# A change to a kernel

A Trainium2 kernel in raw Bass. Each change is traced through the code before it is run; then its result is given, and at the end why.

## The inputs

From the reference program:

~~~python
D_MODEL = 1024
BATCH = 1
SEQ = 512
DEPTH = 1
DEC_BATCH = 8
DEC_SEQ = 1
PAST_LEN = 4096
PAGE_SIZE = 128
D_A = D_MODEL
D_B = D_MODEL
D_C = D_MODEL
K_A = 3
K_B = 31
CHUNK = 128
C_GROUPS = 8
C_HEAD = D_C // C_GROUPS
N_BRANCH = 3
SPLIT_WIDTHS = (D_A, D_A, D_A, D_B, D_B, D_C, D_C, N_BRANCH * D_MODEL)
D_IN_TOTAL = 3 * D_A + 2 * D_B + 2 * D_C + N_BRANCH * D_MODEL
N_EXPERTS = 16
N_EXPERT_GROUPS = 4
EXPERTS_PER_GROUP = N_EXPERTS // N_EXPERT_GROUPS
TOP_K = 2
D_EXPERT = D_MODEL // 2
ALPHA = (2 * DEPTH) ** 0.25
BETA = (8 * DEPTH) ** -0.25
LN_EPS = 1e-5
kernel_name = 'parallel_conv_chunkmlp_moe_decode_step'
_drawn_inputs = setup_inputs
def setup_inputs(seed: int = 0) -> dict:
    key = jax.random.key(seed)
    ks = iter(jax.random.split(key, 40))
    f32 = jnp.float32
    def nrm(shape, scale):
        return jax.random.normal(next(ks), shape, f32) * scale
    return {
        'x_prompt': nrm((BATCH, SEQ, D_MODEL), 1.0),
        'x_sample': nrm((DEC_BATCH, DEC_SEQ, D_MODEL), 1.0),
        'state_conv_a': nrm((DEPTH, DEC_BATCH, K_A - 1, D_A), 1.0),
        'state_conv_b': nrm((DEPTH, DEC_BATCH, K_B - 1, D_B), 1.0),
        'w_in': nrm((DEPTH, D_MODEL, D_IN_TOTAL), D_MODEL ** -0.5),
        'conv_a_w': nrm((DEPTH, K_A, D_A), K_A ** -0.5),
        'w_a_out': nrm((DEPTH, D_A, D_MODEL), BETA * D_A ** -0.5),
        'conv_b_w': nrm((DEPTH, K_B, D_B), K_B ** -0.5),
        'conv_b_bias': nrm((DEPTH, D_B), 0.02),
        'norm_b_g': 1.0 + nrm((DEPTH, D_B), 0.1),
        'norm_b_b': nrm((DEPTH, D_B), 0.02),
        'w_b_out': nrm((DEPTH, D_B, D_MODEL), BETA * D_B ** -0.5),
        'v_norm_g': 1.0 + nrm((DEPTH, D_C), 0.1),
        'v_norm_b': nrm((DEPTH, D_C), 0.02),
        'w_spatial': nrm((DEPTH, C_GROUPS, CHUNK, CHUNK), CHUNK ** -0.5),
        'b_spatial': 1.0 + nrm((DEPTH, C_GROUPS, CHUNK), 0.1),
        'w_c_out': nrm((DEPTH, D_C, D_MODEL), BETA * D_C ** -0.5),
        'w_o': nrm((DEPTH, D_MODEL, D_MODEL), BETA * D_MODEL ** -0.5),
        'ln1_g': 1.0 + nrm((DEPTH, D_MODEL), 0.1),
        'ln1_b': nrm((DEPTH, D_MODEL), 0.02),
        'router_w': nrm((D_MODEL, N_EXPERTS), D_MODEL ** -0.5),
        'router_b': nrm((N_EXPERTS,), 0.01),
        'expert_w_gate': nrm((DEPTH, N_EXPERTS, D_MODEL, D_EXPERT), D_MODEL ** -0.5),
        'expert_w_up': nrm((DEPTH, N_EXPERTS, D_MODEL, D_EXPERT), D_MODEL ** -0.5),
        'expert_w_down': nrm((DEPTH, N_EXPERTS, D_EXPERT, D_MODEL), BETA * D_EXPERT ** -0.5),
        'ln2_g': 1.0 + nrm((DEPTH, D_MODEL), 0.1),
        'ln2_b': nrm((DEPTH, D_MODEL), 0.02),
    }
def setup_inputs(seed=0):
    import zlib
    import numpy as np
    out = dict(_drawn_inputs(seed))
    spreads = {}
    factors = {'norm_b_b': 8.0, 'v_norm_b': 2.778, 'ln2_b': 2.816, 'conv_b_bias': 3.829}
    for name, (base, spread) in spreads.items():
        noise = np.random.default_rng([zlib.crc32(name.encode()), seed]).standard_normal(out[name].shape)
        drawn = base * np.exp(spread * noise) if base else spread * noise
        out[name] = __import__('jax').numpy.asarray(drawn.astype(out[name].dtype))
    for name, factor in factors.items():
        out[name] = (out[name] * factor).astype(out[name].dtype)
    return out
~~~

## The kernel

This version passes the check below. Parts that the changes do not touch are left out, as marked.

~~~python
from contextlib import ExitStack, nullcontext
import concourse.bass as bass
from concourse import mybir
F32 = mybir.dt.float32
F32R = mybir.dt.float32r
BF16 = mybir.dt.bfloat16
I32 = mybir.dt.int32
ALU = mybir.AluOpType
ACT = mybir.ActivationFunctionType
AX = mybir.AxisListType
P = 128
D = 1024
KB = D // P
TP, TS = 512, 8
T = TP + TS
HALF = T // 2
NTB = 5
# ... lines 18 to 51 left out
class Tally:
# ... lines 53 to 60 left out
    def wait(self, lag=0):
        self.eng.wait_ge(self.sem, self.value(lag))
# ... lines 63 to 72 left out
def build(nc, x_prompt, x_sample, state_conv_a, state_conv_b, w_in, conv_a_w, w_a_out, conv_b_w, conv_b_bias,
# ... lines 74 to 86 left out
    with ExitStack() as ctx:
# ... lines 88 to 99 left out
        def sb(name, shape, dt=F32):
            size = 1
            for n in shape[1:]:
                size *= n
            region(name, size * (2 if dt == BF16 else 4))
            return place(name, name, shape, dt)
# ... lines 106 to 136 left out
        y_a = place("y_a", "X_HI", [P, NTB, D])
        h_back = place("h_back", "X_HI", [P, NTB, D], plus=NTB * D * 4)
        ln2_rows = place("ln2_rows", "X_HI", [P, 2, D], plus=2 * NTB * D * 4)
        y_b = place("y_b", "Q_HI", [P, NTB, D])
        CS = D // (P // TS)
        sy_a, sy_b, sh_back = y_a[:, 4, 0:CS], y_b[:, 4, 0:CS], h_back[:, 4, 0:CS]
# ... lines 143 to 163 left out
        eps_t = sb("eps_t", [P, 2])
# ... lines 165 to 189 left out
        s_wa, s_wb = s_max, s_sum
# ... lines 191 to 208 left out
        w_mean = sb("w_mean", [P, KB])
        rw_b = place("rw_b", "acc_b", [P, KB, E])
# ... lines 211 to 217 stand in the diff
        pr = [ctx.enter_context(nc.psum_tensor(f"pr{i}", [P, 2, 512], F32)) for i in range(2)]
        work = [ctx.enter_context(nc.psum_tensor(f"work{i}", [P, 2, 512], F32)) for i in range(2)]
# ... lines 220 to 255 left out
        slots_ready = sem("slots_ready")
# ... lines 257 to 260 left out
        added = sem("added")
        more_posm = sem("more_posm")
        y_a_in, y_b_in = [sem(f"y_a_in{b}") for b in range(NTB)], [sem(f"y_b_in{b}") for b in range(NTB)]
        partial_ready = sem("partial_ready")
        y_read = sem("y_read")
        var_ready, std2_ready, fin_ready = (sem(n) for n in ("var_ready", "std2_ready", "fin_ready"))
        fin_out = [sem("fin_out0"), sem("fin_out1")]
        ln_in, end_mm, end_dve, end_act = sem("ln_in"), sem("end_mm"), sem("end_dve"), sem("end_act")
# ... lines 269 to 281 left out
        first, further = Pass("first_"), Pass("more_")
# ... lines 283 to 293 left out
        def further_passes(eng):
            eng.wait_ge(count_ready, 1)
            return eng.value_load(count_i[0:1, 0:1], min_val=0, max_val=T)
# ... lines 297 to 306 left out
        plain_s = lambda t: t.rearrange("p (x i) -> p i x", i=2)
        paired_s = lambda t: t.rearrange("p (i x) -> p i x", i=2)
# ... lines 309 to 314 stand in the diff
            return ring[:, RING_AT[slots or ("last" if last else kind + "0" if opening else kind)][i]]
        def before_chunk(ps, kind, i, t, last=False, second=False):
# ... lines 317 to 328 left out
        def _(sp):
# ... lines 330 to 385 left out
            def load_back():
# ... lines 387 to 390 left out
                for i, row in enumerate((ln2_g, ln2_b)):
                    sp.dma_start(ln2_rows[:, i, :], row[0].partition_broadcast(P)).then_inc(ln_in, 16)
# ... lines 393 to 395 left out
            def expert_pass(ps, row0, n0):
                def step(e, m, i2, expert):
# ... lines 398 to 400 left out
                    if m == E - 1 and ps is first:
# ... lines 402 to 429 left out
            expert_load(first, 1, TURN[1], "down")
            expert_load(first, 2, TURN[2], "down")
# ... lines 432 to 444 stand in the diff
                sp.wait_ge(first.half_stored, 32)
                sp.wait_ge(partial_ready, NTB - 1)
                for b in range(4):
                    sp.wait_ge(y_b_in[b], 16)
                sp.wait_ge(end_mm, 6)
# ... lines 450 to 465 left out
            sp.wait_ge(fin_out[0], 64)
            sp.wait_ge(fin_out[1], 32)
# ... lines 468 to 470 left out
        def _(pool):
            chain = Tally(pool, pool_chain)
            pool.sem_inc(w_split, 4)
            chain.inc(pool.memset(ident[:], 0.0))
            chain.wait()
# ... lines 476 to 478 left out
            pool.memset(eps_t[:, 1:2], EPS / ALPHA ** 2)
            pool.memset(eps_t[:, 0:1], EPS).then_inc(const_ready, 1)
# ... lines 481 to 491 left out
            chain.inc(pool.memset(tri[:], 1.0))
            pool.memset(ones_b[:], 1.0)
            chain.wait()
# ... lines 495 to 523 left out
            def expert_pass(ps, n0):
                gather(ps, 0, n0)
                def step(e, m, i2, expert):
                    t = e + n0
                    if m == 0 and ps is first:
# ... lines 529 to 537 left out
            chain.inc(pool.memset(spread[:], 1.0))
            chain.wait()
            chain.inc(pool.affine_select(out=spread[:], in_=spread[:], compare_op=ALU.is_ge, fill=0.0, base=0,
                                         pattern=[[1, P]], channel_multiplier=-rows_of))
            chain.wait()
            pool.affine_select(out=spread[:], in_=spread[:], compare_op=ALU.is_ge, fill=0.0, base=rows_of - 1,
                               pattern=[[-1, P]], channel_multiplier=rows_of)
            chain.inc(pool.memset(block_mean[:], 1.0 / D))
            chain.wait()
            chain.inc(pool.affine_select(out=block_mean[:].rearrange("p (s c) -> p s c", c=rows_of), in_=block_mean[:].rearrange("p (s c) -> p s c", c=rows_of),
                                         compare_op=ALU.is_ge, fill=0.0, base=0, pattern=[[-rows_of, TS], [0, rows_of]], channel_multiplier=1))
            chain.wait()
# ... lines 550 to 559 left out
            pool.wait_ge(slots_ready, 3)
            pool.wait_ge(first.stored, 16 * (EARLY + 1))
            pool.wait_ge(first.done["down"], (E - 1) * CH)
            fetch(y_a, slot_early, y_a_in, y_rows[0:EARLY * C, :])
            pool.wait_ge(slots_ready, 4)
            pool.wait_ge(first.stored, 16 * E)
            fetch(y_b, slot_ready, y_b_in, y_rows[0:(E - 1) * C, :], (0, 1))
            pool.wait_ge(end_dve, 3)
            fetch_samples(sy_a, 0, y_a_in, y_rows[0:EARLY * C, :])
# ... lines 569 to 575 stand in the diff
                pool.wait_ge(first.half_stored, 32)
                fetch_samples(sy_b, 2, y_b_in, y_rows[0:E * C, :])
                add_rows()
            with pool.Else():
# ... lines 580 to 586 left out
                fetch(y_a, slot_a, y_a_in, y_rows)
                fetch_samples(sy_a, 1, y_a_in, y_rows)
                fetch(y_b, slot_b, y_b_in, y_rows)
                fetch_samples(sy_b, 2, y_b_in, y_rows)
                add_rows()
        @block.scalar
        def _(act):
            act.sem_inc(evacuated, 2)
            def round_w(slot, use, n):
                act.wait_ge(raw_in[slot], use * 16 + 16)
                act.wait_ge(proj_done, n + 1)
                for h in range(2):
                    k = slice(h * KB // 2, (h + 1) * KB // 2)
                    act.activation(w_hi[:, slot, k], raw[:, slot, k], ACT.Copy).then_inc(w_rounded, 1)
            def evacuate(n, src, out, func=ACT.Copy):
# ... lines 602 to 606 left out
            act.activation(x_hi[:, :, TP:T], pr[1][:, 0, 0:KB * TS].rearrange("p (k s) -> p k s", s=TS), ACT.Copy).then_inc(x_rounded, 1)
            for b in range(4):
# ... lines 609 to 611 left out
                act.activation(x_hi[:, :, b * P:(b + 1) * P], x_tile[b][:].rearrange("p h (k t) -> p (h k) t", t=P), ACT.Copy).then_inc(x_rounded, 1)
            def next_w(s, use, n):
                round_w(1 - s, use if s == 0 else use + 1, n + 1)
            def late_load(r):
# ... lines 616 to 619 left out
                if r == 3:
                    with nc.allow_non_contiguous_dma(reason="one weight per group"):
# ... lines 622 to 626 left out
            def column_block(j, with_loads=False):
                for r, (out, func, g) in enumerate(((halves(ev[0][:]), ACT.Sigmoid, 1), (halves(ev[1][:]), ACT.Copy, 1),
                                                    (None, ACT.Copy, 0), (halves(ev[2][:]), ACT.Copy, 2),
                                                    (halves(ev[3][:]), ACT.Copy, 2), (halves(ev[4][:]), ACT.Copy, 3))):
# ... lines 631 to 634 left out
                    if out is None:
# ... lines 636 to 644 left out
            def round_wo(i):
                act.wait_ge(proj_done, N_WO + i + 1)
                for h in range(2):
                    k = slice(h * KB // 2, (h + 1) * KB // 2)
                    act.wait_ge(wo_centred, KB // 2 * (h + 1))
                    act.activation(w_hi[:, i % 2, k], wo[h][:, :, i * P:(i + 1) * P], ACT.Copy).then_inc(w_rounded, 1)
            def gate_pairs(n0, m0, count, with_b=False, last=False, between=None):
# ... lines 652 to 654 left out
                with (nullcontext(0) if last or between else act.Fori(0, count // 2)) as i:
                    for b in range(2):
                        mm = i * 2 + (m0 + b)
                        for s in range(2):
# ... lines 659 to 665 left out
                            evacuate(n, pr[s], halves(ev[2 * b + s][:]), ACT.Copy if s else ACT.Sigmoid)
# ... lines 667 to 678 left out
            def root(name, k):
# ... lines 680 to 682 left out
                act.activation(halves(std[:]), work[TILE[name]][:, :, 0:HALF], ACT.Sqrt, bias=eps_t[:, 0:1]).then_inc(std_ready, 1)
            def spread_mean():
# ... lines 685 to 687 left out
                act.activation(x_spread[:], rep(x_sum[:], 2, P), ACT.Copy, scale=ALPHA / D).then_inc(x_rounded, 1)
# ... lines 689 to 692 left out
            act.activation(x_mean[:, 0:TP], work[TILE["meanX"]][:, 0, :], ACT.Copy).then_inc(x_mean_ready, 1)
            act.activation(x_mean[:, TP:T], work[TILE["meanX"]][:, 1, 0:TS], ACT.Copy).then_inc(x_mean_ready, 1)
            for c in range(4):
                act.wait_ge(round_done, DONE[f"vt{c}"])
                act.activation(vt[:, c, :].rearrange("p (h t) -> p h t", h=2), work[TILE[f"vt{c}"]][:], ACT.Copy).then_inc(vt_ready, 1)
            act.wait_ge(round_done, DONE["tails"])
            act.activation(tails[:].rearrange("p (h t) -> p h t", h=2), work[TILE["tails"]][0:N_TAIL], ACT.Copy).then_inc(tails_ready, 1)
# ... lines 700 to 709 left out
            act.activation(agg[0:1, 0, 0:1], eps_t[0:1, 0:1], ACT.Sqrt)
            for i in range(KB):
# ... lines 712 to 714 left out
                act.activation(ev[i % 4][:], m[:, i, :], ACT.Square).then_inc(sq_ready, 1)
                act.wait_ge(sq_ready, i + 1)
                act.activation(m[:, i, :], m[:, i, :], ACT.Copy, scale=par[:, i * NROWS + R_L1G:i * NROWS + R_L1G + 1]).then_inc(zg_ready, 1)
            def rounded_parts(ps, kind, s, use, t, free=(), last=False, chunks=range(CH), opening=False, second=False, slots=None):
                act.wait_ge(ps.landed[kind][s], use * 16 + 16)
                for i in chunks:
                    if i not in free:
                        act.wait_ge(*before_chunk(ps, "up" if slots == "up" else kind, i, t + (1 if slots == "up" else 0), last or slots == "down", second))
                    act.activation(rounded(kind, i, last, opening, slots), chunk(kind, s, i), ACT.Copy).then_inc(ps.hi[kind], 1)
            act.wait_ge(var_logits_mm, 1)
            tok_sq = pr[1][:, 0, 0:2 * NTB].rearrange("p (b c) -> p b c", c=2)
            act.activation(r_tok[:, 0:4].unsqueeze(2), tok_sq[:, 0:4, 0:1], ACT.Sqrt, bias=eps_t[:, 0:1]).then_inc(tok_std, 1)
            act.activation(r_tok[0:TS, 4:5].unsqueeze(2), tok_sq[0:TS, 4:5, 0:1], ACT.Sqrt, bias=eps_t[0:TS, 0:1]).then_inc(tok_std, 1)
            act.wait_ge(tok_std, 2)
            act.activation(agg[0:1, 0, 1:2], eps_t[0:1, 0:1], ACT.Exp)
# ... lines 730 to 732 left out
            act.activation(lg[0:E, :].rearrange("p (h t) -> p h t", h=2), pr[0][0:E, :, 0:HALF], ACT.Copy).then_inc(lg_ready, 1)
            act.wait_ge(logits_ready, 1)
            act.activation(probs[:], probs[:], ACT.Exp).then_inc(exp_ready, 1)
            def u_in_last(ps, t, part):
                act.wait_ge(ps.u_turned, t * 2 + 1 + part)
                act.activation(u_hi_last[:, part * FB // 2:(part + 1) * FB // 2].rearrange("p f t -> p (f t)"),
                               pr[1][:, 0, part * FB // 2 * C:(part + 1) * FB // 2 * C], ACT.Copy).then_inc(ps.u_hi_ready, 1)
            def tokens_in(ps, m, t):
                act.wait_ge(ps.turned, t + 2)
                act.activation(hs_hi[:, m % 2].rearrange("p (h k) t -> p h (k t)", h=2), work[0][:, :, 0:KB // 2 * C], ACT.Copy).then_inc(ps.hs_hi_ready, 1)
            def u_in(ps, t):
                act.wait_ge(ps.u_turned, t * 2 + 2)
                act.activation(u_hi[:].rearrange("p f t -> p (f t)"), pr[1][:, 0, 0:FB * C], ACT.Copy).then_inc(ps.u_hi_ready, 2)
            def rows_out(ps, t):
                act.wait_ge(ps.done["down"], t * CH + 2 * CH)
                act.wait_ge(ps.stored, t * 16 + 16)
                act.activation(y_out[:].rearrange("p (h n) -> p h n", h=2), work[1][0:C], ACT.Copy).then_inc(ps.y_ready, 1)
            def last_gate_in(ps, t):
                act.wait_ge(ps.ids_ready, t + 2)
                act.activation(gate_parts[:], pr[1][0:C, 1, 2:5], ACT.Copy, accum_out=last_gate[:]).then_inc(ps.half_ready, 1)
            def last_rows_out(ps, t, q, row0):
                x = E - 1
# ... lines 755 to 760 stand in the diff
                for h in range(2):
                    if ps is first:
                        act.wait_ge(end_dve, 4 + h)
                    act.wait_ge(ps.done["down"], t * CH + CH + 2 * (h + 1))
# ... lines 765 to 774 stand in the diff
            def gate_silu(ps, t):
                act.wait_ge(ps.done["gate"], t * CH + CH)
                act.wait_ge(ps.u_ready, t * 2 + 2)
                act.activation(silu[:], pr[0][0:C, 0, :], ACT.Silu).then_inc(ps.silu_ready, 1)
            def expert_pass(ps, n0, uses, q, row0):
                if ps is further:
# ... lines 781 to 822 left out
                if ps is first:
                    act.wait_ge(end_mm, 1)
                    act.activation(share[:], pr[1][0:C, 1, :], ACT.Copy).then_inc(end_act, 1)
# ... lines 826 to 830 left out
            act.sem_inc(first.y_ready, 1)
            act.wait_ge(h_stored, 16 * NTB)
# ... lines 833 to 865 stand in the diff
                act.activation(r_tok[0:1, 0:1], eps_t[0:1, 0:1], ACT.Sqrt)
                normalised()
            with act.If(n_max < C + 1):
# ... lines 869 to 877 left out
        def _(pe):
# ... lines 879 to 916 left out
            def project(slot, n, hi, lo, wait_free=True, ready=None):
                if wait_free:
                    pe.wait_ge(evacuated, n + 1)
                for k in range(KB):
                    if k % (KB // 2) == 0:
                        pe.wait_ge(w_split, n * 2 + (5 + k // (KB // 2)))
                    if ready is not None:
                        pe.wait_ge(ready, k + 1)
                    for w, x in ((w_hi, hi), (w_hi, lo), (w_lo, hi)):
                        for h in range(2):
                            mm = pe.matmul(pr[slot][:, h, 0:HALF], w[:, slot, k, :], x[:, k, h * HALF:(h + 1) * HALF],
                                           start=(k == 0 and w is w_hi and x is hi), stop=(k == KB - 1 and w is w_lo))
# ... lines 929 to 934 left out
            def project_first():
                for h in range(2):
                    pe.wait_ge(x_split, 4 + h)
                    for k in range(KB):
                        if h == 0 and k % (KB // 2) == 0:
                            pe.wait_ge(w_split, 5 + k // (KB // 2))
                        for w, x in ((w_hi, x_hi), (w_hi, x_lo), (w_lo, x_hi)):
                            mm = pe.matmul(pr[0][:, h, 0:HALF], w[:, 0, k, :], x[:, k, h * HALF:(h + 1) * HALF],
                                           start=(k == 0 and w is w_hi and x is x_hi), stop=(k == KB - 1 and w is w_lo))
# ... lines 944 to 1079 left out
            def product(ps, kind, s, t, hi, lo, out, halves, last=False, chunks=range(CH), lo_waits=False, opening=False, slots=None):
                k_of = CW // (halves * 512)
                for i in chunks:
                    pe.wait_ge(ps.lo_dve[kind], t * CH + (i + 1))
                    w_lo_i, w_hi_i = chunk(kind, s, i, w_e_lo), rounded(kind, i, last, opening, slots)
                    if lo_waits and i == 0:
                        for kk in range(k_of):
                            cols = slice(kk * 512, (kk + 1) * 512)
# ... lines 1088 to 1094 left out
                    for kk in range(k_of):
                        k = i * k_of + kk
                        for h in range(halves):
                            cols = slice(kk * 512 * halves + h * 512, kk * 512 * halves + (h + 1) * 512)
# ... lines 1099 to 1107 left out
            def up_last(ps, t, part, x_hi_t, x_lo_t, chunks=range(CH)):
                k_of = CW // 512
                for i in chunks:
# ... lines 1111 to 1113 left out
                    for kk in range(k_of):
                        k = i * k_of + kk
                        cols = slice(kk * 512 + part * 256, kk * 512 + (part + 1) * 256)
                        for x, w in ((x_hi_t, w_hi_i), (x_hi_t, w_lo_i), (x_lo_t, w_hi_i)):
                            mm = pe.matmul(pr[0][0:C, 1 - part, 0:256], x[:, k, :], w[:, cols], start=(k == 0 and x is x_hi_t and w is w_hi_i),
                                           stop=(k == KB - 1 and x is x_lo_t))
                    if (part, i) in ((0, 3), (1, 0), (1, 1), (1, 3)):
                        mm.then_inc(ps.done["up"], 1)
            def down_last(ps, t, h, part):
                for k in range(part * CH // 2, (part + 1) * CH // 2):
# ... lines 1124 to 1126 left out
                    cols = slice(h * 512, (h + 1) * 512)
                    w_lo_k, w_hi_k = chunk("down", 0, k, w_e_lo), rounded("down", k, True)
                    for x, w in ((u_hi_last, w_hi_k), (u_hi_last, w_lo_k), (u_lo_last, w_hi_k)):
                        mm = pe.matmul(work[0][0:C, h, :], x[:, k, :], w[:, cols], start=(k == 0 and x is u_hi_last and w is w_hi_k),
                                       stop=(k == CH - 1 and x is u_lo_last))
# ... lines 1132 to 1145 left out
            def expert_pass(ps, n0):
                find_ids(ps, n0)
                find_ids(ps, n0 + 1)
                if ps is first:
                    keep_busy(18)
                turn(ps, n0)
                if ps is first:
                    keep_busy(8)
                def step(e, m, i2, expert):
# ... lines 1155 to 1161 left out
                    if m == E - 1:
# ... lines 1163 to 1168 left out
                        if ps is first:
# ... lines 1170 to 1172 left out
                            mm.then_inc(end_mm, 1)
# ... lines 1174 to 1183 left out
                    if m < 15:
                        turn(ps, t + 1, second=ps is first and m == 0, late=0 if ps is first else 16)
# ... lines 1186 to 1190 left out
                if ps is first:
                    pe.wait_ge(const_ready, 6)
                    pe.wait_ge(end_dve, 2)
                    pe.wait_ge(end_act, 1)
                    pe.matmul(pr[1][:, 1, 8:13], spread[:], s_own[:], start=True, stop=True).then_inc(end_mm, 1)
# ... lines 1196 to 1200 left out
                if ps is first:
                    share_last()
            def share_last():
                def others(b, begin=True):
                    for h in range(2):
                        pe.matmul(z_tile[b][:, h, :], ident[:], y_a[:, b, h * D // 2:(h + 1) * D // 2], start=begin, stop=False)
                def own(b, h):
                    n = slice(b * P, (b + 1) * P)
                    cols = slice(h * D // 2, (h + 1) * D // 2)
                    for y in (y_last_hi, y_last_lo):
                        mm = pe.matmul(z_tile[b][:, h, :], share[:, n], y[:, cols], start=b == 0 and y is y_last_hi, stop=y is y_last_lo)
                    return mm
# ... lines 1213 to 1236 stand in the diff
            expert_pass(first, 0)
            def sample_means():
                pe.wait_ge(end_dve, 6)
                pe.matmul(pr[0][:, 0, 2 * CS:2 * CS + 1], block_mean[:], s_agg[:, 0:1], start=True, stop=True).then_inc(end_mm, 1)
                pe.wait_ge(end_act, 7)
                pe.matmul(pr[0][:, 0, 2 * CS + 2:2 * CS + 3], block_mean[:], s_agg[:, 2:3], start=True, stop=True).then_inc(end_mm, 1)
            n_max = further_passes(pe)
            with pe.If(n_max > C):
# ... lines 1245 to 1256 left out
        def _(dve):
            chain = Tally(dve, dve_chain)
            last = [chain]
            def do(ins, tally=chain):
                tally.inc(ins)
                last[0] = tally
            def settle():
                last[0].wait()
# ... lines 1265 to 1270 left out
            to_logits, to_mb, to_count, to_slots = (Tally(dve, s) for s in (logits_ready, mb_ready, count_ready, slots_ready))
            to_var, to_fin = (Tally(dve, s) for s in (var_ready, fin_ready))
# ... lines 1273 to 1293 left out
            for i in range(2):
                dve.wait_ge(round_done, DONE[f"sb{i}"])
                for q in range(2):
                    do(dve.tensor_copy(sb_t[:, 4 * i + 2 * q:4 * i + 2 * q + 2].rearrange("p k s c -> p (k s c)"),
                                       work[TILE[f"sb{i}"]][:, q, 0:480]), chain if q == 0 else to(setup_done))
# ... lines 1299 to 1310 left out
            def branches(j):
# ... lines 1312 to 1316 left out
                gates.wait(1)
                do(dve.tensor_copy(blk(tail_b, j, 0, 38), b_pad[:, TP:TP + 38]))
                gates.wait()
# ... lines 1320 to 1331 left out
                chain.wait(1)
                do(dve.tensor_tensor(blk(p_lo, j), acc_a[:], blk(p_hi, j).bitcast(F32), ALU.subtract), to(a_split))
                do(dve.tensor_scalar(conv_odd, b_pad[:, 1:1 + TP], col(j, R_CONVB + 1), None, ALU.mult))
                for k in range(2, KC - 1):
                    acc = conv_odd if k % 2 else conv_even
                    chain.wait(1)
                    do(dve.scalar_tensor_tensor(acc, b_pad[:, k:k + TP], col(j, R_CONVB + k), acc, ALU.mult, ALU.add))
                chain.wait(1)
# ... lines 1340 to 1432 left out
            for i in range(KB):
# ... lines 1434 to 1437 left out
                gates.wait()
# ... lines 1439 to 1523 left out
            def behind(ins):
                chain.wait(1)
# ... lines 1526 to 1560 left out
            def pick_weights():
# ... lines 1562 to 1568 left out
                step(dve.reciprocal(s_sum[:], s_sum[:]))
# ... lines 1570 to 1572 left out
            def weigh_last():
                x = TURN[E - 1]
                own = lambda t: t[:, :, x:x + 1].rearrange("p b o -> p (b o)")
                part = lambda j: last_cols[:, :, j:j + 1].rearrange("p b o -> p (b o)")
                do(dve.tensor_tensor(s_t[:], own(oh1), s_w1[:], ALU.mult))
                do(dve.tensor_copy(last_cols[:, :, 0:2], id_cols[:]))
                step(dve.tensor_tensor(s_max[:], own(oh2), s_w2[:], ALU.mult))
# ... lines 1580 to 1584 left out
                last[0] = chain
# ... lines 1586 to 1600 left out
            def gated_part(ps, t, part):
                dve.wait_ge(ps.silu_ready, t + 2)
                dve.wait_ge(ps.done["up"], t * CH + (CH if part else 1))
                cols = slice(part * 256, (part + 1) * 256)
                dve.tensor_tensor(u[:, cols], silu[:, cols], pr[0][0:C, 1 - part, 0:256], ALU.mult).then_inc(ps.u_ready, 1)
# ... lines 1606 to 1608 left out
                dve.tensor_tensor(u_lo_last[:, f].rearrange("p f t -> p (f t)"), pr[1][:, 0, part * FB // 2 * C:(part + 1) * FB // 2 * C],
                                  u_hi_last[:, f].rearrange("p f t -> p (f t)").bitcast(F32), ALU.subtract).then_inc(ps.u_lo_ready, 1)
            def u_low(ps, t):
# ... lines 1612 to 1617 stand in the diff
                    keep_positions()
                take_ids(ps, 0, n0)
                mark(ps, TURN[1])
                if ps is first:
                    pick_weights()
# ... lines 1623 to 1628 stand in the diff
                    t, s, last_s = e + n0, m % 3, (m - 1) % 3
                    if m == E - 1:
# ... lines 1631 to 1634 left out
                        if ps is first:
# ... lines 1636 to 1640 left out
                    else:
                        tokens_low(ps, 0, t)
                        if ps is first:
# ... lines 1644 to 1663 left out
                    if ps is first and m == 13:
                        find_slots()
                    if ps is first and m == 14:
# ... lines 1667 to 1674 left out
                if ps is first:
                    dve.wait_ge(back_in, 48)
                    partial(0, 16)
                low_parts(ps, "down", 0, t, (2,), last=True)
                u_low_last(ps, t, 1)
                if ps is first:
                    spread_samples()
# ... lines 1682 to 1687 stand in the diff
            s_wm = s_w2
            def find_slots():
# ... lines 1690 to 1703 left out
            def order_slots():
                step(dve.tensor_tensor(s_t[:], s_slot, s_slot2, ALU.is_gt))
                do(dve.tensor_tensor(s_wa[:], s_w2[:], s_t[:], ALU.mult))
# ... lines 1707 to 1710 left out
                do(dve.tensor_tensor(s_wa[:], s_wa[:], s_w1[:], ALU.add))
# ... lines 1712 to 1716 left out
                own = id_cols[0:TS, 0, 1:2]
                do(dve.tensor_copy(s_w1[:].unsqueeze(2), mb[:, :, TURN[E - 1]:TURN[E - 1] + 1]))
                do(dve.tensor_tensor(s_own[:, 1:2], s_t[0:TS, 4:5], own, ALU.subtract))
                do(dve.tensor_tensor(s_own[:, 2:3], s_ps[0:TS, 4:5], own, ALU.subtract))
                step(dve.tensor_scalar(s_pos[:, 0, :], s_t[:], float(EARLY * C - 1), None, ALU.min))
                do(dve.tensor_copy(slot_early[:], s_pos[:, 0, :]), to_slots)
                step(dve.tensor_tensor(s_own[:, 0:1], s_pos[0:TS, 0, 4:5], own, ALU.subtract))
            def ready_slots():
                do(dve.tensor_tensor(s_wm[:], s_wb[:], s_w1[:], ALU.mult))
                step(dve.tensor_tensor(s_pos[:, 1, :], s_t[:], s_ps[:], ALU.subtract))
                do(dve.tensor_tensor(s_wm[:], s_wb[:], s_wm[:], ALU.subtract))
                step(dve.tensor_tensor(s_pos[:, 1, :], s_pos[:, 1, :], s_w1[:], ALU.mult))
                do(dve.tensor_tensor(s_w1[:], s_wm[:], s_w1[:], ALU.add))
                step(dve.tensor_tensor(s_pos[:, 1, :], s_pos[:, 1, :], s_ps[:], ALU.add))
                step(dve.tensor_scalar(s_pos[:, 1, :], s_pos[:, 1, :], float((E - 1) * C - 1), None, ALU.min))
                do(dve.tensor_copy(s_own[:, 3:4], s_wa[0:TS, 4:5]))
                do(dve.tensor_copy(s_own[:, 4:5], s_w1[0:TS, 4:5]), Tally(dve, end_dve, 1))
                last[0] = chain
                do(dve.tensor_copy(slot_ready[:], s_pos[:, 1, :]), to_slots)
                last[0] = chain
# ... lines 1737 to 1739 left out
            def spread_samples():
                last[0] = chain
                dve.wait_ge(end_mm, 2)
# ... lines 1743 to 1745 left out
            def others_first():
                dve.wait_ge(partial_ready, 1)
                dve.wait_ge(y_b_in[0], 16)
                step(dve.scalar_tensor_tensor(y_a[:, 0, :], y_b[:, 0, :], s_wm[:, 0:1], y_a[:, 0, :], ALU.mult, ALU.add))
            def partial(b, landed):
                dve.wait_ge(y_a_in[b], landed)
                to = y_a[:, b, :] if landed == 16 else z_tile[b][:].rearrange("p h t -> p (h t)")
                dve.scalar_tensor_tensor(plain(to), plain(y_a[:, b, :]), s_wa[:, b:b + 1], paired(h_back[:, b, :]), ALU.mult,
                                         ALU.add).then_inc(partial_ready, 1)
            def sample_partial(landed):
                dve.wait_ge(y_a_in[4], landed)
# ... lines 1757 to 1836 stand in the diff
                    dve.wait_ge(more_posm, q + 1)
                    expert_pass(further, q * E)
                dve.wait_ge(back_in, 96)
# ... lines 1840 to 1846 stand in the diff
_OUTS = [(1, 512, 1024), (8, 1, 1024), (1, 1, 2, 1024), (1, 1, 30, 1024), (1, 8, 2, 1024), (1, 8, 30, 1024), (1, 8, 1, 1024)]
def kernel(**inputs):
# ... lines 1849 to 1854 left out
    for name in _INS:
        a = _np.ascontiguousarray(inputs[name])
        arrays[f"in_{name}_dram"] = a
        args.append(nc.dram_tensor(f"in_{name}_dram", a.shape, _mybir.dt.from_np(a.dtype), kind="ExternalInput").ap())
    for i, shape in enumerate(_OUTS):
        args.append(nc.dram_tensor(f"out_{i}_dram", shape, _mybir.dt.float32, kind="ExternalOutput").ap())
    build(nc, *args)
    r = _run(nc, [arrays], core_ids=[0])
    return tuple(r.results[0][f"out_{i}_dram"] for i in range(len(_OUTS)))
~~~

## The check

Each version is built for the chip and then run in the instruction-level simulator with its race detector on. The run must end, and the outputs must be finite and agree with the reference within bounds. A version can fail by a data race, a semaphore race, a deadlock, NaN or inf, wrong values, a read of memory that it has not written, or a refusal by the build. The simulator fills memory that was never written with NaN and refuses most reads of bytes that still belong to an earlier tile. The race detector takes semaphore waits and drains, with what follows from them, as order. Queue order serves between TensorE's matmuls and transposes, except in the row-tile case below; on another engine it does not order a compute instruction's write after an earlier compute instruction's read, whatever the distance. It also counts as data races, when nothing orders them, two engines on one PSUM bank and 32-partition quadrant, reads included; two matmuls from different row tiles of one tiling mode into one bank and quadrant; and two Pool instructions in which different Q7 cores both read or both write the same 16 partitions, the cores being counted from each operand's start partition. A wait on an engine's compute instruction covers its earlier compute instructions. Most reads of SBUF or PSUM bytes last written under another tensor's name are refused, padding included.

## Change 1, to the kernel above

~~~diff
--- before.py
+++ after.py
@@ -211,7 +211,7 @@
         rw_s = place("rw_s", "acc_b", [P, E], plus=KB * E * 4)
         b_logit = sb("b_logit", [P, E])
         r_tok = sb("r_tok", [P, NTB])
-        agg = sb("agg", [P, 2, 4])
+        agg = sb("agg", [P, 4, 4])
         last_cols = sb("last_cols", [P, NTB, 5], BF16)
         last_gate, gate_parts = sb("last_gate", [C, 1]), sb("gate_parts", [C, 3])
         assert cursor[0] <= nc.sbuf_usable_end - 64, (cursor[0], nc.sbuf_usable_end)
@@ -309,6 +309,8 @@
         z_tile = (pr[0], work[1], pr[1], work[0])
         wide = lambda t: t.rearrange("p (h n) -> p h n", h=2)
         sz_in, sz = pr[0][:, 0, CS:2 * CS], pr[0][:, 0, 0:CS]
+        SUMMED, NORMED = (1, 2, 3, 6), (4, 5, 7)
+        ROOTED = (2, 4, 6, 10)
         def chunk(kind, slot, i, of=w_e):
             return of[kind][slot][:, i * CW:(i + 1) * CW]
         def rounded(kind, i, last=False, opening=False, slots=None):
@@ -432,13 +434,11 @@
             sp.sem_inc(first.stored, 16)
             expert_pass(first, 0, 0)
             def results_out():
-                for b in range(2):
+                for b in range(3):
                     sp.wait_ge(added, b + 1)
                     sp.dma_start(y_prompt[0, b * P:(b + 1) * P, :], y_b[:, b, :]).then_inc(fin_out[0], 16)
-                sp.wait_ge(fin_ready, 1)
+                sp.wait_ge(fin_ready, 3)
                 sp.dma_start(y_sample[:, 0, :].rearrange("s (c f) -> (s c) f", f=CS), sy_a).then_inc(fin_out[0], 16)
-                sp.wait_ge(added, 3)
-                sp.dma_start(y_prompt[0, 2 * P:3 * P, :], y_b[:, 2, :]).then_inc(fin_out[0], 16)
             n_max = further_passes(sp)
             with sp.If(n_max > C):
                 sp.wait_ge(first.stored, 16 * E)
@@ -569,7 +569,7 @@
             fetch(y_b, slot_ready, y_b_in, y_rows[0:(E - 1) * C, :], (2, 3))
             def add_rows():
                 for b in range(3):
-                    pool.wait_ge(std2_ready, (5, 8, 9)[b])
+                    pool.wait_ge(std2_ready, (7, 8, 11)[b])
                     pool.tensor_tensor(y_b[:, b, :], y_a[:, b, :], ln2_rows[:, 1, :], ALU.add).then_inc(added, 1)
             n_max = further_passes(pool)
             with pool.If(n_max < C + 1):
@@ -755,6 +755,9 @@
                 act.wait_ge(ps.half_ready, q * 3 + 1)
                 half = lambda h: slice(h * D // 2, (h + 1) * D // 2)
                 if ps is first:
+                    act.wait_ge(slots_ready, 4)
+                    act.wait_ge(y_a_in[3], 16)
+                    act.activation(y_a[:, 3, :], y_a[:, 3, :], ACT.Copy, scale=s_wa[:, 3:4]).then_inc(end_act, 1)
                     for h in range(2):
                         act.wait_ge(ps.done["down"], t * CH + CH + 2 * (h + 1))
                         act.activation(y_last_hi[:, half(h)], work[0][0:C, h, :], ACT.Copy, scale=last_gate[:]).then_inc(end_act, 1)
@@ -765,10 +768,6 @@
                     act.activation(y_last[:, half(h)], work[0][0:C, h, :], ACT.Copy, scale=last_gate[:]).then_inc(ps.half_ready, 1)
                     act.wait_ge(ps.half_ready, q * 3 + (h + 2))
                     act.dma_start(y_rows[bass.ds(x * C + row0, C), half(h)], y_last[:, half(h)]).then_inc(ps.half_stored, 16)
-                if ps is first:
-                    act.wait_ge(slots_ready, 4)
-                    act.wait_ge(y_a_in[3], 16)
-                    act.activation(y_a[:, 3, :], y_a[:, 3, :], ACT.Copy, scale=s_wa[:, 3:4]).then_inc(end_act, 1)
                 if ps is further:
                     act.wait_ge(ps.stored, t * 16 + 16)
                     act.sem_inc(ps.y_ready, 1)
@@ -833,33 +832,32 @@
             n_max = further_passes(act)
             expert_pass(first, 0, (0, 0, 0), 0, 0)
             def deviation(b):
-                s = b % 2
-                act.wait_ge(var_ready, (1, 2, 4, 7)[b])
-                act.activation(wide(y_b[:, b, :]), z_tile[b][:], ACT.Square, bias=agg[:, s, 1:2],
-                               accum_out=agg[:, s, 2:3]).then_inc(std2_ready, 1)
-                act.wait_ge(std2_ready, (1, 3, 6, 10)[b])
-                act.activation(agg[:, s, 3:4], agg[:, s, 2:3], ACT.Sqrt, scale=1.0 / D, bias=eps_t[:, 1:2]).then_inc(std2_ready, 1)
+                act.wait_ge(var_ready, SUMMED[b])
+                act.activation(wide(y_b[:, b, :]), z_tile[b][:], ACT.Square, bias=agg[:, b, 1:2],
+                               accum_out=agg[:, b, 2:3]).then_inc(std2_ready, 1)
+                act.wait_ge(std2_ready, ROOTED[b] - 1)
+                act.activation(agg[:, b, 3:4], agg[:, b, 2:3], ACT.Sqrt, scale=1.0 / D, bias=eps_t[:, 1:2]).then_inc(std2_ready, 1)
             def scaled(b):
-                act.wait_ge(var_ready, (3, 5, 6)[b])
-                act.activation(y_a[:, b, :], y_a[:, b, :], ACT.Copy, scale=agg[:, b % 2, 3:4]).then_inc(std2_ready, 1)
+                act.wait_ge(var_ready, NORMED[b])
+                act.activation(y_a[:, b, :], y_a[:, b, :], ACT.Copy, scale=agg[:, b, 3:4]).then_inc(std2_ready, 1)
             def normalised():
                 deviation(0)
                 deviation(1)
-                act.wait_ge(var_ready, 3)
+                deviation(2)
+                act.wait_ge(var_ready, NORMED[0])
                 act.activation(sz_in, sy_a, ACT.Copy).then_inc(end_act, 1)
                 scaled(0)
-                deviation(2)
+                scaled(1)
+                deviation(3)
+                scaled(2)
                 act.wait_ge(end_mm, 7)
                 act.activation(s_agg[:, 1:2], pr[0][:, 0, 2 * CS:2 * CS + 1], ACT.Copy, scale=-1.0).then_inc(end_act, 1)
                 act.wait_ge(end_act, 6)
                 act.activation(sy_b, sz, ACT.Square, bias=s_agg[:, 1:2], accum_out=s_agg[:, 2:3]).then_inc(end_act, 1)
-                scaled(1)
                 act.wait_ge(end_mm, 8)
                 act.activation(s_agg[:, 3:4], pr[0][:, 0, 2 * CS + 2:2 * CS + 3], ACT.Sqrt, bias=eps_t[:, 1:2]).then_inc(end_act, 1)
-                scaled(2)
-                deviation(3)
                 for h in range(2):
-                    act.wait_ge(fin_ready, 2 + h)
+                    act.wait_ge(fin_ready, 1 + h)
                     cols = slice(h * D // 2, (h + 1) * D // 2)
                     act.dma_start(y_prompt[0, 3 * P:4 * P, cols], y_a[:, 3, cols]).then_inc(fin_out[1], 16)
             def finish():
@@ -1213,24 +1211,25 @@
                 pe.wait_ge(partial_ready, 2)
                 others(1)
                 for h in range(2):
-                    pe.wait_ge(end_act, 2 + h)
+                    pe.wait_ge(end_act, 3 + h)
                     pe.wait_ge(end_dve, 4 + h)
                     mm = own(0, h)
                 mm.then_inc(end_mm, 1)
                 own(1, 0)
                 own(1, 1).then_inc(end_mm, 1)
+                pe.wait_ge(partial_ready, 3)
+                others(2)
+                own(2, 0)
+                own(2, 1).then_inc(end_mm, 1)
                 pe.wait_ge(first.half_ready, 3)
                 pe.wait_ge(back_in, 48)
                 by_pair = h_back[:, 3, :].rearrange("p (i g) -> p g i", i=2)
                 for h in range(2):
                     pe.matmul(z_tile[3][:, h, :].rearrange("p (g i) -> p g i", i=2), ident[:], by_pair[:, h * D // 4:(h + 1) * D // 4, :], start=True, stop=False)
-                pe.wait_ge(end_act, 4)
+                pe.wait_ge(end_act, 2)
                 others(3, False)
-                pe.wait_ge(partial_ready, 3)
-                others(2)
-                for b in (2, 3):
-                    own(b, 0)
-                    own(b, 1).then_inc(end_mm, 1)
+                own(3, 0)
+                own(3, 1).then_inc(end_mm, 1)
             pe.sem_inc(first.turned, 1)
             pe.sem_inc(first.done["down"], CH)
             pe.wait_ge(h_tok_ready, NTB)
@@ -1612,6 +1611,7 @@
                 dve.wait_ge(ps.u_hi_ready, t * 2 + 2)
                 dve.tensor_tensor(u_lo[:].rearrange("p f t -> p (f t)"), pr[1][:, 0, 0:FB * C],
                                   u_hi[:].rearrange("p f t -> p (f t)").bitcast(F32), ALU.subtract).then_inc(ps.u_lo_ready, 2)
+            largest = []
             def expert_pass(ps, n0):
                 mark(ps, TURN[0])
                 if ps is first:
@@ -1623,6 +1623,7 @@
                 take_ids(ps, 1, n0 + 1)
                 if ps is first:
                     weigh_last()
+                    largest.append(further_passes(dve))
                 if ps is further:
                     low_parts(ps, "gate", 0, n0, opening=True)
                 def step(e, m, i2, expert):
@@ -1682,6 +1683,7 @@
                 low_parts(ps, "down", 0, t, (3,), last=True)
                 if ps is first:
                     partial(1, 16)
+                    partial(2, 16)
                     share_low(0)
                     share_low(1)
                     others_first()
@@ -1757,80 +1759,75 @@
                 dve.scalar_tensor_tensor(plain_s(sy_a), plain_s(sy_a), s_spread[:, 3:4], paired_s(sh_back), ALU.mult, ALU.add).then_inc(partial_ready, 1)
             def share_low(h):
                 cols = slice(h * D // 2, (h + 1) * D // 2)
-                dve.wait_ge(end_act, 2 + h)
+                dve.wait_ge(end_act, 3 + h)
                 dve.scalar_tensor_tensor(y_last_lo[:, cols], work[0][0:C, h, :], last_gate[:], y_last_hi[:, cols].bitcast(F32), ALU.mult,
                                          ALU.subtract).then_inc(end_dve, 1)
-            def partials_late():
-                partial(2, 16)
-                sample_partial(16)
             def partials_again():
                 for b in range(4):
                     partial(b, 32)
                 sample_partial(32)
                 do(dve.tensor_copy(s_wm[:], s_w1[:]))
                 settle()
-            def results(late_partials=None):
+            def results(usual):
                 def summed_up(b):
-                    s = b % 2
-                    dve.wait_ge(y_b_in[b], 16 if late_partials else 32)
+                    dve.wait_ge(y_b_in[b], 16 if usual else 32)
                     dve.wait_ge(end_mm, b + 3)
-                    others, weight = (y_a[:, 0, :], 1.0) if late_partials and b == 0 else (y_b[:, b, :], s_wm[:, b:b + 1])
+                    others, weight = (y_a[:, 0, :], 1.0) if usual and b == 0 else (y_b[:, b, :], s_wm[:, b:b + 1])
                     step(dve.scalar_tensor_tensor(z_tile[b][:], wide(others), weight, z_tile[b][:], ALU.mult, ALU.add,
-                                                  accum_out=agg[:, s, 0:1]))
-                    do(dve.tensor_scalar(agg[:, s, 1:2], agg[:, s, 0:1], -1.0 / D, None, ALU.mult), to_var)
+                                                  accum_out=agg[:, b, 0:1]))
+                    do(dve.tensor_scalar(agg[:, b, 1:2], agg[:, b, 0:1], -1.0 / D, None, ALU.mult), to_var)
                 def normalise(b):
-                    s = b % 2
-                    to_var.wait(0 if b == 3 else 1)
+                    dve.wait_ge(var_ready, SUMMED[b])
                     out = z_tile[3][:] if b == 3 else wide(y_a[:, b, :])
-                    dve.wait_ge(std2_ready, (1, 3, 6, 10)[b])
-                    do(dve.scalar_tensor_tensor(out, z_tile[b][:], agg[:, s, 1:2], wide(ln2_rows[:, 0, :]), ALU.add, ALU.mult))
-                    dve.wait_ge(std2_ready, (2, 4, 7, 11)[b])
+                    dve.wait_ge(std2_ready, ROOTED[b] - 1)
+                    do(dve.scalar_tensor_tensor(out, z_tile[b][:], agg[:, b, 1:2], wide(ln2_rows[:, 0, :]), ALU.add, ALU.mult))
+                    dve.wait_ge(std2_ready, ROOTED[b])
                     chain.wait()
                     if b < 3:
-                        do(dve.reciprocal(agg[:, s, 3:4], agg[:, s, 3:4]), to_var)
+                        do(dve.reciprocal(agg[:, b, 3:4], agg[:, b, 3:4]), to_var)
                         return
-                    do(dve.reciprocal(agg[:, s, 3:4], agg[:, s, 3:4]))
+                    do(dve.reciprocal(agg[:, b, 3:4], agg[:, b, 3:4]))
                     settle()
                     for h in range(2):
                         cols = slice(h * D // 2, (h + 1) * D // 2)
-                        do(dve.scalar_tensor_tensor(y_a[:, 3, cols], z_tile[3][:, h, :], agg[:, s, 3:4], ln2_rows[:, 1, cols], ALU.mult,
+                        do(dve.scalar_tensor_tensor(y_a[:, 3, cols], z_tile[3][:, h, :], agg[:, b, 3:4], ln2_rows[:, 1, cols], ALU.mult,
                                                     ALU.add), to_fin)
                 last[0] = chain
                 summed_up(0)
                 summed_up(1)
-                if late_partials:
-                    late_partials()
+                if usual:
+                    sample_partial(16)
+                summed_up(2)
                 normalise(0)
-                summed_up(2)
+                normalise(1)
+                summed_up(3)
+                normalise(2)
                 dve.wait_ge(y_b_in[4], 16)
                 dve.wait_ge(end_act, 5)
                 dve.wait_ge(partial_ready, NTB - 1)
                 do(dve.scalar_tensor_tensor(sz, sy_b, s_spread[:, 4:5], sz_in, ALU.mult, ALU.add, accum_out=s_agg[:, 0:1]), Tally(dve, end_dve, 5))
                 last[0] = chain
-                normalise(1)
-                normalise(2)
-                summed_up(3)
+                normalise(3)
+                last[0] = chain
                 dve.wait_ge(end_act, 8)
                 do(dve.scalar_tensor_tensor(sz, sz, s_agg[:, 1:2], sln2[:, 0, :], ALU.add, ALU.mult))
                 do(dve.reciprocal(s_agg[:, 3:4], s_agg[:, 3:4]))
                 settle()
                 do(dve.scalar_tensor_tensor(sy_a, sz, s_agg[:, 3:4], sln2[:, 1, :], ALU.mult, ALU.add), to_fin)
-                last[0] = chain
-                normalise(3)
             dve.sem_inc(first.ids_ready, 1)
             dve.sem_inc(first.u_ready, 2)
             dve.wait_ge(const_ready, 5)
             expert_pass(first, 0)
+            n_max = largest[0]
             counts = (chain.n, to_var.n, to_fin.n, to_slots.n)
-            n_max = further_passes(dve)
             with dve.If(n_max < C + 1):
                 dve.wait_ge(ln_in, 16 * 2 * (TS + 1))
-                results(partials_late)
+                results(True)
             chain.n, to_var.n, to_fin.n, to_slots.n = counts
             with dve.Else():
                 dve.sem_inc(further.ids_ready, 1)
                 dve.sem_inc(further.u_ready, 2)
-                partials_late()
+                sample_partial(16)
                 dve.wait_ge(first.half_ready, 3)
                 with dve.Fori(0, PASSES - 1) as q:
                     dve.tensor_scalar(posm[:], posm[:], -float(C), None, ALU.add).then_inc(more_posm, 1)
@@ -1840,7 +1837,7 @@
                 partials_again()
                 dve.wait_ge(partial_ready, 2 * NTB - 1)
                 dve.wait_ge(ln_in, 2 * 16 * 2 * (TS + 1))
-                results()
+                results(False)
 _INS = ['x_prompt', 'x_sample', 'state_conv_a', 'state_conv_b', 'w_in', 'conv_a_w', 'w_a_out', 'conv_b_w', 'conv_b_bias',
         'norm_b_g', 'norm_b_b', 'w_b_out', 'v_norm_g', 'v_norm_b', 'w_spatial', 'b_spatial', 'w_c_out', 'w_o', 'ln1_g', 'ln1_b',
         'router_w', 'router_b', 'expert_w_gate', 'expert_w_up', 'expert_w_down', 'ln2_g', 'ln2_b']
~~~

### Trace

1. Hunks in order.
 - `agg` grows from `[P,2,4]` to `[P,4,4]`, which is 32 more bytes per partition.
 - `SUMMED`, `NORMED` and `ROOTED` are new count tables.
 - SP stores three rows on `added`, then the samples on `fin_ready` 3.
 - Pool waits on `std2_ready` (7, 8, 11).
 - The ACT scaling of `y_a[:, 3]` moves ahead of `y_last_hi`, which renumbers `end_act`.
 - ACT `deviation`/`scaled`/`normalised` are reordered.
 - PE issues `others(2)`/`own(2)` before block 3, in banks `pr[1]`.
 - DVE loads the count early through `largest`.
 - `partial(2, 16)` moves into the expert pass.
 - DVE `results` is reordered, with the sample output last.

2. `var_ready` on DVE. The order is `summed_up(0)`, `summed_up(1)`, `summed_up(2)`, `normalise(0)`, `normalise(1)`, `summed_up(3)`, `normalise(2)`, giving 1, 2, 3, 4, 5, 6, 7. Thus sums are 1, 2, 3, 6 and norms 4, 5, 7, equal to `SUMMED` and `NORMED`. `normalise(3)` adds nothing here, since its reciprocal goes to `chain`.

3. `std2_ready` on ACT. `deviation(0)` gives 1, 2; `deviation(1)` 3, 4; `deviation(2)` 5, 6; `scaled(0)` 7; `scaled(1)` 8; `deviation(3)` 9, 10; `scaled(2)` 11. `ROOTED` is (2, 4, 6, 10), the square counts are one less, and Pool's (7, 8, 11) name the three scalings. All increments come from one in-order engine, so each count names one instruction.

4. `end_act`. `share` is 1, the `y_a[:, 3]` scaling 2, `y_last_hi` 3 and 4, `sz_in` 5, the sample mean 6, the square 7, the root 8. PE waits 3+h and 2; `share_low` waits 3+h; later waits of 5, 6, 7, 8 still match. The call of `last_rows_out` is among omitted lines, but the earlier numbering (`share` 1, then 2+h) already placed it after `share`.

5. `fin_ready`, `fin_out`, `partial_ready`. `normalise(3)` gives `fin_ready` 1 and 2, the samples 3: ACT waits `1 + h`, SP waits 3. `fin_out[0]` gets 3 + 1 DMAs, 64. `partial_ready` is 1, 2, 3 in the expert pass and 4 from `sample_partial(16)` in either branch; five more give 9 = `2 * NTB - 1`.

6. Could ACT's earlier wait on `y_a_in[3]` close a cycle? The fetch needs `slots_ready` 3, `first.stored` 16*(EARLY+1) and `done["down"]` (E-1)*CH. The initial PE increment of CH makes the last of these E-2 finished experts. None needs `last_rows_out`. `slots_ready` 4 comes from `ready_slots`, whose second `end_dve` count is needed by PE's `spread` matmul, itself ahead of `spread_samples`. DVE's own earlier `partial(0, 16)` relies on the same group of fetches. No cycle follows. `s_wa` is ordered by the `slots_ready` 4 wait, which moved along with the block.

7. Does `others(2)` overwrite `pr[1]` too early? It formerly sat behind `half_ready` 3. Readers of `pr[1]` include ACT's `share`, `gate_parts` and `u_in_last`, and DVE's `u_low_last` and `spread_samples`. PE has waited `end_act` 4, and ACT reached it after `act.wait_ge(ps.half_ready, q * 3 + 1)`, so the `gate_parts` read is finished; the earlier ACT reads are covered too. DVE's reads precede `partial(2, 16)`, whose increment PE awaits with `pe.wait_ge(partial_ready, 3)`. The dropped ordering is thus replaced. `own(2)` reads both halves of `y_last_lo` after `end_dve` 5.

8. Block 3 uses `work[0]`, read by `share_low` and by ACT's `y_last` copies. `pe.wait_ge(first.half_ready, 3)` stays ahead of the first write, and those copies wait on `end_dve` 4+h. `own(3)` has `start=False` after `by_pair` opened each bank, and no other group opens in between. `end_mm` remains 3, 4, 5, 6 for blocks 0 to 3.

9. `partial(2, 16)` reads `h_back[:, 2]`. The printed `dve.wait_ge(back_in, 48)` comes earlier on DVE; it was the only printed wait for this read before as well, and the load itself is omitted. PE's `others(2)` gets the written row through count 3.

10. PSUM pairs in the tail. During `deviation(0)` on `pr[0]`, DVE may be in `summed_up(1)` on `work[1]` or `summed_up(2)` on `pr[1]`. `normalise(b)` waits for the square through `ROOTED[b] - 1`. `deviation(3)` reads `work[0]` after var 6 while DVE is in `normalise(2)` on `pr[1]`. PSUM bank collisions raise an error even for two reads, per the Trainium skill's PSUM page; these pairs hold different banks.

11. `sz_in` overwrites part of `pr[0]` bank 0 after `NORMED[0]` = 4. That reciprocal follows `chain.wait()`, so `normalise(0)` has finished reading. ACT's own square of block 0 completed before its wait at `std2_ready` 1. `sample_partial(16)` precedes count 4, so `sy_a` is ready. From there the chain `end_act` 5, `end_dve` 6, `end_mm` 7, `end_act` 7, `end_mm` 8, `end_act` 8 admits one engine to that bank at a time; meanwhile `normalise(3)` is in `work[0]`.

12. Progress of the tail. ACT's `deviation(2)` needs var 3, which needs `y_b_in[2]` and `end_mm` 5, both independent of ACT's tail. `deviation(3)` needs var 6, before which DVE needs only `std2_ready` 4. DVE's sample sum needs `end_act` 5, issued before `scaled(0)`. ACT's `end_mm` 7 follows that sum, which comes before `normalise(3)`; that last needs 9 and 10, already issued. No circle remains.

13. SBUF reuse. `normalise(b)` writes `y_a[:, b]` after PE's read through `end_mm` b+3; for block 0 the reader is the settled `summed_up(0)`. Squares land in `y_b[:, b]` after DVE's `SUMMED[b]`, and Pool's sums follow the scalings. `agg` columns are now separate per block. The final `sy_a` write follows the `end_act` 5 wait for ACT's copy.

14. Could the early `further_passes(dve)` wait for an increment DVE itself makes later? The counting line is omitted. ACT calls `further_passes(act)` before `expert_pass(first, ...)`, hence before any `tokens_in`. DVE's steps start with `tokens_low`, which depends on ACT's tokens. So the count must already be issued before the steps; the printed calls between the load and the steps contain no first-pass work. The wait can be met.

15. Tally handling: after the two `to_fin` writes, `last[0] = chain` is set again, and the sample `settle()` waits on its own reciprocal. Saved `counts` restore the Else branch after the same trace position. There `results(False)` finds `sample_partial` already redone by `partials_again`.

16. Space: 32 extra bytes, and the full total cannot be formed from what is printed.

17. Weighing: every renumbered count agrees. The riskiest access is the earlier `others(2)` into `pr[1]`, closed by `pe.wait_ge(partial_ready, 3)` together with `pe.wait_ge(end_act, 3 + h)`. Residual doubt lies in the omitted count and allocation lines. The forecast is a pass.

Verdict before the run: it passes the check (chance of passing: 87 in 100).

### Result

The version passed the check. It also gave the right result on a Trainium2 chip.

## Why change 1 passed

A near version deadlocked:

~~~text
DeadlockException: Deadlock detected!
simulate(): machine quiescent with 5 timeline(s) still parked — deadlock:
  Core 0: DVE waits for an instruction of its own.
  The program has branches, so an instruction said to be still to come may never run.
  Core 0: DVE is stuck at I-10011 (TensorLoad, kernel.py:296): count_ready (Sem158) is 0 and must be >= 1. DVE I-10023 (TensorCopy, kernel.py:1559) would add 1, but comes 6 instructions after this wait, on the same engine.
[cut]
~~~

From that version to this one:

~~~diff
--- before.py
+++ after.py
@@ -1612,4 +1612,5 @@
                 dve.tensor_tensor(u_lo[:].rearrange("p f t -> p (f t)"), pr[1][:, 0, 0:FB * C],
                                   u_hi[:].rearrange("p f t -> p (f t)").bitcast(F32), ALU.subtract).then_inc(ps.u_lo_ready, 2)
+            largest = []
             def expert_pass(ps, n0):
                 mark(ps, TURN[0])
@@ -1623,4 +1624,5 @@
                 if ps is first:
                     weigh_last()
+                    largest.append(further_passes(dve))
                 if ps is further:
                     low_parts(ps, "gate", 0, n0, opening=True)
@@ -1816,6 +1818,6 @@
             dve.sem_inc(first.u_ready, 2)
             dve.wait_ge(const_ready, 5)
-            n_max = further_passes(dve)
             expert_pass(first, 0)
+            n_max = largest[0]
             counts = (chain.n, to_var.n, to_fin.n, to_slots.n)
             with dve.If(n_max < C + 1):
~~~

The place most easily broken is where DVE loads the token count. `further_passes` first does `eng.wait_ge(count_ready, 1)`, and `count_ready` is raised by DVE itself: `to_count` is a `Tally(dve, s)` over it. A wait placed ahead of that increment on the same in-order engine can never be met.

The near version had `n_max = further_passes(dve)` before `expert_pass(first, 0)`. Its run stopped with DVE stuck at the `TensorLoad`, `count_ready (Sem158) is 0 and must be >= 1`, while DVE's own `TensorCopy` I-10023 `would add 1, but comes 6 instructions after this wait, on the same engine`. All five timelines parked.

In this version `largest.append(further_passes(dve))` stands after `weigh_last()`, inside the first pass and ahead of its steps, and `n_max = largest[0]` only reuses the value at the `If`. The old kernel was safe because it loaded the count after the whole of `expert_pass(first, 0)`. The rule comes from the code and the message: an engine must issue the increment before its own wait.

The rest of the reordering holds by its counts: `SUMMED`, `NORMED` and `ROOTED` match the issue order, and the earlier `others(2)` into `pr[1]` follows `pe.wait_ge(end_act, 3 + h)` and `pe.wait_ge(partial_ready, 3)`.

The trace in hindsight. The forecast was right. Step 14 decided it: it asked whether the early count load waits on DVE's own later increment, and used ACT's `further_passes(act)`, which precedes ACT's token work, to place that increment ahead of the steps. The near run fits: the increment is 6 instructions after a load placed before the pass. Step 14 lacked the left-out counting line, step 4 the omitted call of `last_rows_out`, step 9 the omitted row load, and step 16 the omitted allocations. The result settles those four doubts for the inputs run. Step 17 named `others(2)` as the riskiest access rather than the count load; the closing lines it quoted there are true.

To carry over. When a register load with a semaphore wait is moved earlier on an engine, find which engine raises that semaphore; if it is the same engine, check that the raising instruction is still issued before the moved wait.
